# Order of the SBUF tensors inside the feed-forward scope that shares its bytes with the mixer scope

A Trainium2 kernel in raw Bass, reviewed for correctness before it was run.

## The reference

~~~python
import jax, jax.numpy as jnp
from jax import lax
import numpy as np
import math
D_MODEL = 1024
BATCH = 1
SEQ = 256
DEPTH = 2
HEAD_DIM = 64
ROPE_THETA = 10000.0
A_HEADS = 8
A_CONFIGS = ((128, 1), (512, 4), (2048, 16))
B_HEADS = 8
B_KV_HEADS = 2
B_WINDOW = 128
C_HEADS = 8
IDX_HEADS = 8
IDX_DIM = 64
TOPK_MAX = 256
QUERY_BLOCK = 128
BAND_BLOCK = 128
D_FF = 2816
LN_EPS = 1e-5
DN_ALPHA = (2 * DEPTH) ** 0.25
DN_BETA = (8 * DEPTH) ** -0.25
A_W = A_HEADS * HEAD_DIM
B_QW = B_HEADS * HEAD_DIM
B_KW = B_KV_HEADS * HEAD_DIM
C_W = C_HEADS * HEAD_DIM
IN_SIZES = (A_W, A_W, A_W,
            B_QW, B_KW, B_KW,
            C_W, HEAD_DIM, HEAD_DIM,
            IDX_HEADS * IDX_DIM, IDX_DIM, IDX_HEADS,
            D_MODEL, D_MODEL, D_MODEL)
D_IN = sum(IN_SIZES)
def layer_norm(x, g, b):
    xf = x.astype(jnp.float32)
    mu = xf.mean(-1, keepdims=True)
    var = jnp.square(xf - mu).mean(-1, keepdims=True)
    y = (xf - mu) * lax.rsqrt(var + LN_EPS)
    return (y * g.astype(jnp.float32) + b.astype(jnp.float32)).astype(x.dtype)
def rope_tables(positions, dim):
    inv = ROPE_THETA ** (-jnp.arange(0, dim, 2, dtype=jnp.float32) / dim)
    ang = positions.astype(jnp.float32)[..., None] * inv
    return jnp.cos(ang), jnp.sin(ang)
def apply_rope(t, cos, sin):
    tf = t.astype(jnp.float32)
    t1, t2 = jnp.split(tf, 2, axis=-1)
    c = cos[:, :, None, :]
    s = sin[:, :, None, :]
    return jnp.concatenate([t1 * c - t2 * s, t2 * c + t1 * s], axis=-1).astype(t.dtype)
def swiglu(x, w_in, w_out):
    gate, up = jnp.split(x @ w_in, 2, axis=-1)
    return (jax.nn.silu(gate) * up) @ w_out
def banded_attention(q, k, v, max_dist, sink=None):
    n, l, h, dh = q.shape
    g = k.shape[2]
    r = h // g
    blk = BAND_BLOCK
    nb = -(-l // blk)
    pad = nb * blk - l
    qp = jnp.pad(q, ((0, 0), (0, pad), (0, 0), (0, 0))).reshape(n, nb, blk, g, r, dh)
    def kv_blocks(t):
        tp = jnp.pad(t, ((0, 0), (blk, pad), (0, 0), (0, 0))).reshape(n, nb + 1, blk, g, dh)
        return jnp.concatenate([tp[:, :-1], tp[:, 1:]], axis=2)
    kb, vb = kv_blocks(k), kv_blocks(v)
    s = jnp.einsum('nbqgrd,nbkgd->nbgrqk', qp, kb, preferred_element_type=jnp.float32) * (dh ** -0.5)
    qi = jnp.arange(blk)[:, None]
    kj = jnp.arange(2 * blk)[None, :]
    dist = qi + blk - kj
    kpos = jnp.arange(nb)[:, None, None] * blk - blk + kj[None]
    valid = (dist >= 0) & (dist <= max_dist) & (kpos >= 0)
    s = jnp.where(valid[:, None, None], s, -jnp.inf)
    m = s.max(-1)
    if sink is not None:
        sk = sink.astype(jnp.float32).reshape(g, r)[:, :, None]
        m = jnp.maximum(m, sk)
    p = jnp.exp(s - m[..., None])
    den = p.sum(-1)
    if sink is not None:
        den = den + jnp.exp(sk - m)
    o = jnp.einsum('nbgrqk,nbkgd->nbqgrd', p.astype(v.dtype), vb, preferred_element_type=jnp.float32)
    o = o / den.transpose(0, 1, 4, 2, 3)[..., None]
    o = o.reshape(n, nb * blk, h, dh)[:, :l].astype(q.dtype)
    lse = (m + jnp.log(den)).transpose(0, 1, 4, 2, 3).reshape(n, nb * blk, h)[:, :l]
    return o, lse
def dilated_attention(q, k, v):
    b, s, h, dh = q.shape
    outs, lses = [], []
    for window, dil in A_CONFIGS:
        def fold(t):
            return t.reshape(b, s // dil, dil, h, dh).transpose(0, 2, 1, 3, 4).reshape(b * dil, s // dil, h, dh)
        o, lse = banded_attention(fold(q), fold(k), fold(v), window // dil)
        outs.append(o.reshape(b, dil, s // dil, h, dh).transpose(0, 2, 1, 3, 4).reshape(b, s, h, dh))
        lses.append(lse.reshape(b, dil, s // dil, h).transpose(0, 2, 1, 3).reshape(b, s, h))
    wts = jax.nn.softmax(jnp.stack(lses, 0), axis=0)
    o = jnp.einsum('cbsh,cbshd->bshd', wts, jnp.stack(outs, 0).astype(jnp.float32))
    return o.astype(q.dtype)
def dsa_attention(q, k, v, q_idx, k_idx, w_idx):
    b, s, h, dh = q.shape
    k_sel = min(TOPK_MAX, s // 4)
    nq = s // QUERY_BLOCK
    key_pos = jnp.arange(s)
    gather = jax.vmap(lambda t, ix: t[ix])
    def block(i):
        start = i * QUERY_BLOCK
        qb = lax.dynamic_slice_in_dim(q, start, QUERY_BLOCK, axis=1)
        qib = lax.dynamic_slice_in_dim(q_idx, start, QUERY_BLOCK, axis=1)
        wb = lax.dynamic_slice_in_dim(w_idx, start, QUERY_BLOCK, axis=1)
        qpos = start + jnp.arange(QUERY_BLOCK)
        causal = key_pos[None, :] <= qpos[:, None]
        dots = jnp.einsum('bqhd,bsd->bqhs', qib, k_idx, preferred_element_type=jnp.float32)
        score = jnp.einsum('bqhs,bqh->bqs', jax.nn.relu(dots), wb.astype(jnp.float32))
        score = jnp.where(causal[None], score, -jnp.inf)
        _, idx = lax.top_k(score, k_sel)
        sel_valid = idx <= qpos[None, :, None]
        kg = gather(k, idx)
        vg = gather(v, idx)
        att = jnp.einsum('bqhd,bqkd->bhqk', qb, kg, preferred_element_type=jnp.float32) * (dh ** -0.5)
        att = jnp.where(sel_valid[:, None], att, -jnp.inf)
        p = jax.nn.softmax(att, axis=-1)
        return jnp.einsum('bhqk,bqkd->bqhd', p.astype(v.dtype), vg,
                          preferred_element_type=jnp.float32).astype(q.dtype)
    out = lax.map(block, jnp.arange(nq))
    return out.transpose(1, 0, 2, 3, 4).reshape(b, s, h, dh)
def hybrid_mixer(x, cos, sin, w_in, sink_b, w_br_a, w_br_b, w_br_c, w_out):
    b, s, _ = x.shape
    proj = x @ w_in
    splits = [int(c) for c in np.cumsum(IN_SIZES)[:-1]]
    (qa, ka, va, qb, kb, vb, qc, kc, vc, qi, ki, wi, ga, gb, gc) = jnp.split(proj, splits, axis=-1)
    def heads(t, nh):
        return t.reshape(b, s, nh, -1)
    o_a = dilated_attention(apply_rope(heads(qa, A_HEADS), cos, sin),
                            apply_rope(heads(ka, A_HEADS), cos, sin),
                            heads(va, A_HEADS)).reshape(b, s, A_W)
    o_b, _ = banded_attention(apply_rope(heads(qb, B_HEADS), cos, sin),
                              apply_rope(heads(kb, B_KV_HEADS), cos, sin),
                              heads(vb, B_KV_HEADS), B_WINDOW - 1, sink_b)
    o_b = o_b.reshape(b, s, B_QW)
    o_c = dsa_attention(apply_rope(heads(qc, C_HEADS), cos, sin),
                        apply_rope(heads(kc, 1), cos, sin)[:, :, 0],
                        vc,
                        apply_rope(heads(qi, IDX_HEADS), cos, sin),
                        apply_rope(heads(ki, 1), cos, sin)[:, :, 0],
                        wi).reshape(b, s, C_W)
    merged = (jax.nn.sigmoid(ga) * (o_a @ w_br_a)
              + jax.nn.sigmoid(gb) * (o_b @ w_br_b)
              + jax.nn.sigmoid(gc) * (o_c @ w_br_c))
    return merged @ w_out
def first_inputs(seed: int = 0) -> dict:
    key = jax.random.key(seed)
    ks = jax.random.split(key, 16)
    f32 = jnp.float32
    def nrm(k, shape, scale):
        return jax.random.normal(k, shape, f32) * scale
    x = jax.random.normal(ks[0], (BATCH, SEQ, D_MODEL), f32)
    offs = jax.random.randint(ks[1], (BATCH, 1), 0, 4096, dtype=jnp.int32)
    positions = jnp.arange(SEQ, dtype=jnp.int32)[None, :] + offs
    return {
        "x": x,
        "positions": positions,
        "w_in": nrm(ks[2], (DEPTH, D_MODEL, D_IN), D_MODEL ** -0.5),
        "sink_b": nrm(ks[3], (DEPTH, B_HEADS), 0.5),
        "w_br_a": nrm(ks[4], (DEPTH, A_W, D_MODEL), A_W ** -0.5),
        "w_br_b": nrm(ks[5], (DEPTH, B_QW, D_MODEL), B_QW ** -0.5),
        "w_br_c": nrm(ks[6], (DEPTH, C_W, D_MODEL), C_W ** -0.5),
        "w_out": nrm(ks[7], (DEPTH, D_MODEL, D_MODEL), D_MODEL ** -0.5 * DN_BETA),
        "ffn1_in": nrm(ks[8], (DEPTH, D_MODEL, 2 * D_FF), D_MODEL ** -0.5),
        "ffn1_out": nrm(ks[9], (DEPTH, D_FF, D_MODEL), D_FF ** -0.5 * DN_BETA),
        "ffn2_in": nrm(ks[10], (DEPTH, D_MODEL, 2 * D_FF), D_MODEL ** -0.5),
        "ffn2_out": nrm(ks[11], (DEPTH, D_FF, D_MODEL), D_FF ** -0.5 * DN_BETA),
        "ln_g": 1.0 + nrm(ks[12], (DEPTH, 3, D_MODEL), 0.02),
        "ln_b": nrm(ks[13], (DEPTH, 3, D_MODEL), 0.02),
    }
def first_block(x, positions, w_in, sink_b, w_br_a, w_br_b, w_br_c, w_out,
              ffn1_in, ffn1_out, ffn2_in, ffn2_out, ln_g, ln_b):
    cos, sin = rope_tables(positions, HEAD_DIM)
    for l in range(DEPTH):
        x = layer_norm(DN_ALPHA * x + 0.5 * swiglu(x, ffn1_in[l], ffn1_out[l]), ln_g[l, 0], ln_b[l, 0])
        x = layer_norm(DN_ALPHA * x + hybrid_mixer(x, cos, sin, w_in[l], sink_b[l], w_br_a[l],
                                                   w_br_b[l], w_br_c[l], w_out[l]),
                       ln_g[l, 1], ln_b[l, 1])
        x = layer_norm(DN_ALPHA * x + 0.5 * swiglu(x, ffn2_in[l], ffn2_out[l]), ln_g[l, 2], ln_b[l, 2])
    return x
D_ATTN = D_MODEL // 2
ATTN_HEADS = D_ATTN // HEAD_DIM
Q_BLOCK = 128
D_CONV = D_MODEL // 4
CONV_K = 3
D_POOL = D_MODEL // 4
POOL_WINDOWS = (2, 4, 8, 16)
POOL_GROUPS = len(POOL_WINDOWS)
POOL_GROUP_DIM = D_POOL // POOL_GROUPS
POOL_OUT_DIM = D_MODEL // POOL_GROUPS
N_BRANCHES = 3
D_FF_2 = -(-8 * D_MODEL // (3 * 256)) * 256
EPS = 1e-6
IN_SIZES_2 = (D_ATTN, D_ATTN, D_ATTN, ATTN_HEADS, D_CONV, D_CONV, D_CONV, D_POOL, N_BRANCHES * D_MODEL)
D_IN_2 = sum(IN_SIZES_2)
IN_SPLITS = tuple(int(v) for v in np.cumsum(IN_SIZES_2)[:-1])
def rmsnorm(x, g):
    xf = x.astype(jnp.float32)
    y = xf * lax.rsqrt(jnp.mean(xf * xf, axis=-1, keepdims=True) + EPS)
    return (y * g.astype(jnp.float32)).astype(x.dtype)
def forgetting_attention(q, k, v, logf):
    S = q.shape[2]
    c = jnp.cumsum(logf, axis=-1)
    scale = HEAD_DIM ** -0.5
    outs = []
    for i in range(S // Q_BLOCK):
        q0, q1 = i * Q_BLOCK, (i + 1) * Q_BLOCK
        qb = q[:, :, q0:q1]
        kb = k[:, :, :q1]
        vb = v[:, :, :q1]
        logits = jnp.einsum('bhqd,bhkd->bhqk', qb, kb, preferred_element_type=jnp.float32) * scale
        logits = logits + (c[:, :, q0:q1, None] - c[:, :, None, :q1])
        causal = (q0 + jnp.arange(Q_BLOCK))[:, None] >= jnp.arange(q1)[None, :]
        logits = jnp.where(causal, logits, -jnp.inf)
        p = jax.nn.softmax(logits, axis=-1)
        outs.append(jnp.einsum('bhqk,bhkd->bhqd', p.astype(vb.dtype), vb))
    return jnp.concatenate(outs, axis=2)
def short_conv_mixer(u, b_gate, c_gate, w):
    S = u.shape[1]
    z = c_gate * u
    zp = jnp.pad(z, ((0, 0), (CONV_K - 1, 0), (0, 0)))
    conv = w[0] * zp[:, 0:S]
    for j in range(1, CONV_K):
        conv = conv + w[j] * zp[:, j:j + S]
    return b_gate * conv
def pooling_mixer(u, w_grp, scale):
    Bsz, S, _ = u.shape
    uf = u.astype(jnp.float32)
    cs = jnp.cumsum(uf, axis=1)
    t = jnp.arange(S, dtype=jnp.float32)
    groups = []
    for g, w in enumerate(POOL_WINDOWS):
        sl = slice(g * POOL_GROUP_DIM, (g + 1) * POOL_GROUP_DIM)
        csg = cs[:, :, sl]
        lagged = jnp.pad(csg[:, :S - w], ((0, 0), (w, 0), (0, 0)))
        counts = jnp.minimum(t + 1.0, float(w))[None, :, None]
        groups.append((csg - lagged) / counts - uf[:, :, sl])
    d = jnp.stack(groups, axis=2).astype(u.dtype)
    out = jnp.einsum('bsgc,gcd->bsgd', d, w_grp).reshape(Bsz, S, D_MODEL)
    return out * scale
def second_inputs(seed: int = 0) -> dict:
    key = jax.random.key(seed)
    ks = jax.random.split(key, 16)
    nrm = lambda k, shape, fan_in: jax.random.normal(k, shape, jnp.float32) * (fan_in ** -0.5)
    return {
        "x": jax.random.normal(ks[0], (BATCH, SEQ, D_MODEL), jnp.float32),
        "norm_mix_g": 1.0 + 0.02 * jax.random.normal(ks[1], (DEPTH, D_MODEL), jnp.float32),
        "w_in": nrm(ks[2], (DEPTH, D_MODEL, D_IN_2), D_MODEL),
        "forget_b": jax.random.uniform(ks[3], (DEPTH, ATTN_HEADS), jnp.float32, 2.0, 5.0),
        "q_norm_g": 1.0 + 0.02 * jax.random.normal(ks[4], (DEPTH, HEAD_DIM), jnp.float32),
        "k_norm_g": 1.0 + 0.02 * jax.random.normal(ks[5], (DEPTH, HEAD_DIM), jnp.float32),
        "w_attn_out": nrm(ks[6], (DEPTH, D_ATTN, D_MODEL), D_ATTN),
        "conv_w": nrm(ks[7], (DEPTH, CONV_K, D_CONV), CONV_K),
        "w_conv_out": nrm(ks[8], (DEPTH, D_CONV, D_MODEL), D_CONV),
        "pool_w": nrm(ks[9], (DEPTH, POOL_GROUPS, POOL_GROUP_DIM, POOL_OUT_DIM), POOL_GROUP_DIM),
        "pool_scale": 1.0 + 0.1 * jax.random.normal(ks[10], (DEPTH, D_MODEL), jnp.float32),
        "w_o": nrm(ks[11], (DEPTH, D_MODEL, D_MODEL), D_MODEL),
        "norm_ffn_g": 1.0 + 0.02 * jax.random.normal(ks[12], (DEPTH, D_MODEL), jnp.float32),
        "w_ffn_in": nrm(ks[13], (DEPTH, D_MODEL, 2 * D_FF_2), D_MODEL),
        "w_ffn_out": nrm(ks[14], (DEPTH, D_FF_2, D_MODEL), D_FF_2),
    }
def second_block(x, norm_mix_g, w_in, forget_b, q_norm_g, k_norm_g, w_attn_out, conv_w,
              w_conv_out, pool_w, pool_scale, w_o, norm_ffn_g, w_ffn_in, w_ffn_out):
    Bsz, S, _ = x.shape
    def heads(t):
        return t.reshape(Bsz, S, ATTN_HEADS, HEAD_DIM).transpose(0, 2, 1, 3)
    for l in range(DEPTH):
        h = rmsnorm(x, norm_mix_g[l])
        proj = h @ w_in[l]
        q, k, v, f_logit, cx, cb, cc, px, gate_logit = jnp.split(proj, IN_SPLITS, axis=-1)
        qh = rmsnorm(heads(q), q_norm_g[l])
        kh = rmsnorm(heads(k), k_norm_g[l])
        vh = heads(v)
        logf = jax.nn.log_sigmoid((f_logit + forget_b[l]).astype(jnp.float32)).transpose(0, 2, 1)
        a = forgetting_attention(qh, kh, vh, logf).transpose(0, 2, 1, 3).reshape(Bsz, S, D_ATTN)
        y_attn = a @ w_attn_out[l]
        y_conv = short_conv_mixer(cx, cb, cc, conv_w[l]) @ w_conv_out[l]
        y_pool = pooling_mixer(px, pool_w[l], pool_scale[l])
        g = jax.nn.sigmoid(gate_logit).reshape(Bsz, S, N_BRANCHES, D_MODEL)
        merged = g[:, :, 0] * y_attn + g[:, :, 1] * y_conv + g[:, :, 2] * y_pool
        x = x + merged @ w_o[l]
        h = rmsnorm(x, norm_ffn_g[l])
        gt, up = jnp.split(h @ w_ffn_in[l], 2, axis=-1)
        x = x + (jax.nn.silu(gt) * up) @ w_ffn_out[l]
    return x
def setup_inputs(seed=0):
    out = dict(first_inputs(seed))
    for name, value in second_inputs(seed + 1).items():
        if name != "x":
            out[name + "_2"] = value
    return out
def reference(
    x, positions, w_in, sink_b, w_br_a, w_br_b, w_br_c, w_out, ffn1_in, ffn1_out, ffn2_in,
    ffn2_out, ln_g, ln_b, norm_mix_g_2, w_in_2, forget_b_2, q_norm_g_2, k_norm_g_2,
    w_attn_out_2, conv_w_2, w_conv_out_2, pool_w_2, pool_scale_2, w_o_2, norm_ffn_g_2,
    w_ffn_in_2, w_ffn_out_2,
):
    x = first_block(
        x, positions, w_in, sink_b, w_br_a, w_br_b, w_br_c, w_out, ffn1_in, ffn1_out, ffn2_in,
        ffn2_out, ln_g, ln_b,
    )
    return second_block(
        x, norm_mix_g_2, w_in_2, forget_b_2, q_norm_g_2, k_norm_g_2, w_attn_out_2, conv_w_2,
        w_conv_out_2, pool_w_2, pool_scale_2, w_o_2, norm_ffn_g_2, w_ffn_in_2, w_ffn_out_2,
    )
_drawn_inputs = setup_inputs
def setup_inputs(seed=0):
    import zlib
    import numpy as np
    out = dict(_drawn_inputs(seed))
    spreads = {}
    factors = {'sink_b': 8.0, 'q_norm_g_2': 8.0, 'k_norm_g_2': 8.0, 'norm_ffn_g_2': 2.988}
    for name, (base, spread) in spreads.items():
        noise = np.random.default_rng([zlib.crc32(name.encode()), seed]).standard_normal(out[name].shape)
        drawn = base * np.exp(spread * noise) if base else spread * noise
        out[name] = __import__('jax').numpy.asarray(drawn.astype(out[name].dtype))
    for name, factor in factors.items():
        out[name] = (out[name] * factor).astype(out[name].dtype)
    return out
~~~

## The kernel before

This version passed the check below.

Parts that the change does not touch are left out, as marked.

~~~python
from contextlib import ExitStack
import numpy as np
import concourse.bass as bass
from concourse import mybir
F32 = mybir.dt.float32
F32R = mybir.dt.float32r
I32 = mybir.dt.int32
ALU = mybir.AluOpType
ACT = mybir.ActivationFunctionType
AX = mybir.AxisListType.X
P = 128
SEQ, DM, LAYERS = 256, 1024, 2
TT = SEQ // P
KT = DM // P
HD = 64
HEADS = 8
DFF = 2816
PANEL = 512
FJ = DFF // 256
RING = 3
CH = 2048
DN_ALPHA = float((2 * LAYERS) ** 0.25)
LN_EPS, RMS_EPS = 1e-5, 1e-6
TOPK = 64
LAG = 16
SCALE = HD ** -0.5
MASKED = -1e30
TAKEN = -3e38
MAGIC = 12582912.0
EXTRA = RING
PHASES = ["ffn", "mix1", "ffn"] * LAYERS + ["mix2", "ffn"] * LAYERS
PH2 = 3 * LAYERS
CHUNKS = {"ffn": 3 * FJ, "mix1": 36, "mix2": 30}
BASE = [sum(CHUNKS[kind] for kind in PHASES[:ph]) for ph in range(len(PHASES) + 1)]
G = [base // RING for base in BASE]
FFNS = [ph for ph, kind in enumerate(PHASES) if kind == "ffn"]
ACC_BEFORE = [sum(3 if kind == "ffn" else 2 for kind in PHASES[:ph]) for ph in range(len(PHASES))]
QA, KA, VA, QB, KB, VB, QC, KC, VC, QI, KI, WI, GATES1 = (
    0, 512, 1024, 1536, 2048, 2176, 2304, 2816, 2880, 2944, 3456, 3520, 3528)
NARROW = [(KB, 128), (KC, 64), (KI, 64), (VB, 128), (VC, 64), (WI, 8)]
MISC_W = sum(n for _, n in NARROW)
Q2, K2, V2, F2, CX2, CC2, GATES2 = 0, 512, 1024, 1536, 1544, 2056, 2568
def two_pi_parts():
    rest, parts = 2 * np.pi, []
    for _ in range(4):
        step = 2.0 ** (np.floor(np.log2(rest)) - 7)
        part = np.floor(rest / step) * step
        parts.append(float(part))
        rest -= part
    return parts + [float(rest)]
def shape_constants():
    t = np.arange(P)[:, None] + P
    s = np.arange(SEQ)[None, :]
    dist = t - s
    count = (dist <= 128) + 0 * dist + (dist % 4 == 0) + (dist % 16 == 0)
    count = np.where(dist >= 0, count, 0)
    mask_a = np.where(count > 0, np.log(np.maximum(count, 1)), MASKED)
    mask_b = np.where((dist >= 0) & (dist <= 127), 0.0, MASKED)
    causal = np.where(dist >= 0, 0.0, MASKED)
    up_to = (np.arange(P)[:, None] <= np.arange(SEQ)[None, :]).astype(np.float32)
    inv = 10000.0 ** (-np.arange(0, HD, 2) / HD)
    wide = np.concatenate(
        [np.eye(P), np.broadcast_to(np.concatenate([inv, inv]), (P, HD)), mask_a, mask_b, causal, up_to], 1)
    pool = np.zeros((P, 2, SEQ))
    for ch in range(2):
        for half in range(2):
            w = (2, 4, 8, 16)[2 * ch + half]
            pool[64 * half:64 * half + 64, ch] = 1.0 / np.minimum(np.arange(SEQ) + 1.0, w)
    return {"c_wide": wide.astype(np.float32), "c_pool": pool.astype(np.float32)}
def narrow_columns(w_in):
    return np.concatenate([np.asarray(w_in)[:, :, c:c + n] for c, n in NARROW], 2)
def transposed_input(x):
    return np.asarray(x)[0].T.reshape(KT, P, SEQ).transpose(1, 0, 2)
def build_program(nc, d, out):
    with ExitStack() as ctx:
        def sem(name):
            return ctx.enter_context(nc.semaphore(name))
        def sb(name, shape, dt=F32, scope=ctx):
            return scope.enter_context(nc.sbuf_tensor(name, shape, dt))
        def bank(name):
            return ctx.enter_context(nc.psum_tensor(name, [P, PANEL], F32))
        A = [bank("bankA0"), bank("bankA1")]
        O = [bank(f"bankO{i}") for i in range(4)]
        T = [bank("bankT0"), bank("bankT1")]
        w_hi = sb("w_hi", [P, RING + 1, CH], F32R)
        w_lo = sb("w_lo", [P, RING + 1, CH], F32R)
        xT = sb("xT", [P, 2, KT, SEQ], F32R)
        xT_hi, xT_lo = xT[:, 0, :, :], xT[:, 1, :, :]
        with ExitStack() as down:
            hT_hi = sb("hT_hi", [P, 2, SEQ], F32R, scope=down)
            hT_lo = sb("hT_lo", [P, 2, SEQ], F32R, scope=down)
            last_hi = sb("last_hi", [P, 2, SEQ], F32R, scope=down)
            last_lo = sb("last_lo", [P, 2, SEQ], F32R, scope=down)
            mid_hi = sb("mid_hi", [P, 2, SEQ], F32R, scope=down)
            mid_lo = sb("mid_lo", [P, 2, SEQ], F32R, scope=down)
            late_hi = sb("late_hi", [P, CH], F32R, scope=down)
            late_lo = sb("late_lo", [P, CH], F32R, scope=down)
        oT_hi = {"B": sb("oT_hiB", [P, 4, SEQ], F32R)}
        oT_lo = {"B": sb("oT_loB", [P, 4, SEQ], F32R)}
        with ExitStack() as channels:
            conv_hi = sb("conv_hi", [P, 2, SEQ], F32R, scope=channels)
            conv_lo = sb("conv_lo", [P, 2, SEQ], F32R, scope=channels)
            pool_hi = sb("pool_hi", [P, 2, SEQ], F32R, scope=channels)
            pool_lo = sb("pool_lo", [P, 2, SEQ], F32R, scope=channels)
            z_pad = sb("z_pad", [P, 2, 2 + SEQ], scope=channels)
            run_b = sb("run_b", [P, 2, LAG + SEQ], scope=channels)
            inv_count = sb("inv_count", [P, 2, SEQ], scope=channels)
            conv_taps = sb("conv_taps", [P, 2, 3], scope=channels)
            wf_raw = sb("wf_raw", [P, KT, HEADS], scope=channels)
            wf = sb("wf", [P, KT, 2 * HEADS], F32R, scope=channels)
            qk_gain = sb("qk_gain", [P, 2, HD], scope=channels)
            forget = sb("forget", [P, 4, TT, HEADS], scope=channels)
        oT_hi["C"] = sb("oT_hiC", [P, 4, SEQ], F32R)
        oT_lo["C"] = sb("oT_loC", [P, 4, SEQ], F32R)
        with ExitStack() as early:
            ka_T = sb("ka_T", [P, 4, SEQ], scope=early)
            rope_tmp = sb("rope_tmp", [P, PANEL], scope=early)
        oT_hi["A"] = sb("oT_hiA", [P, 4, SEQ], F32R)
        oT_lo["A"] = sb("oT_loA", [P, 4, SEQ], F32R)
        pT = sb("pT", [P, CH])
        w_raw = sb("w_raw", [P, RING, CH])
        with ExitStack() as first:
            first_hi = sb("first_hi", [P, CH], F32R, scope=first)
            first_lo = sb("first_lo", [P, CH], F32R, scope=first)
        qi_T = sb("qi_T", [P, 4, SEQ])
        qc_T = sb("qc_T", [P, 4, SEQ])
        kx_T = sb("kx_T", [P, 4, SEQ])
        va = sb("va", [P, TT, 512])
        sink = sb("sink", [P, HEADS])
        x = sb("x", [P, TT, DM])
        wide = sb("wide", [P, 128 + 4 * SEQ + HD])
        ident = wide[:, 0:P]
        inv_freq = wide[:, P:P + HD]
        mask_a, mask_b, causal, up_to = (wide[:, P + HD + i * SEQ:P + HD + (i + 1) * SEQ] for i in range(4))
        cos = sb("cos", [P, TT, HD])
        sin = sb("sin", [P, TT, HD])
        stats = sb("stats", [P, TT, 2, 6])
        mean_var = sb("mean_var", [P, TT, 2])
        var_eps = sb("var_eps", [P, TT, 16])
        rstd = sb("rstd", [P, TT, 16])
        sum_sq = sb("sum_sq", [P, TT, 8])
        qk_var = sb("qk_var", [P, 2, TT, HEADS])
        qk_rstd = sb("qk_rstd", [P, 2, TT, HEADS])
        minus_half = sb("minus_half", [P, 16])
        pos_i = sb("pos_i", [P, TT], I32)
        pos_f = sb("pos_f", [P, TT])
        with ExitStack() as ff:
            gb = sb("gb", [P, 2, DM], scope=ff)
            h_sb = sb("h_sb", [P, 512], scope=ff)
            th_sb = sb("th_sb", [P, 512], scope=ff)
            hn = sb("hn", [P, TT, DM], scope=ff)
            mix_gain = sb("mix_gain", [P, DM], scope=ff)
            spare_hi = sb("spare_hi", [P, CH], F32R, scope=ff)
            spare_lo = sb("spare_lo", [P, CH], F32R, scope=ff)
            own_hi = sb("own_hi", [P, CH], F32R, scope=ff)
            own_lo = sb("own_lo", [P, CH], F32R, scope=ff)
        with ExitStack() as mx:
            q_raw = sb("q_raw", [P, TT, PANEL], scope=mx)
            rope_out = sb("rope_out", [P, TT, PANEL], scope=mx)
            S_sb = sb("S_sb", [P, 6, PANEL], scope=mx)
            merged = S_sb[:, 0:4, :].rearrange("p (t n) c -> p t (n c)", t=TT)
            misc = sb("misc", [P, TT, MISC_W], scope=mx)
            gates = sb("gates", [P, TT, 3 * DM], scope=mx)
            bias_c = sb("bias_c", [P, TT, SEQ], scope=mx)
            max8 = sb("max8", [P, TT, 8], scope=mx)
            nmax = sb("nmax", [P, TT, 3, HEADS], scope=mx)
            rsum = sb("rsum", [P, TT, 3, HEADS], scope=mx)
            rinv = sb("rinv", [P, TT, HEADS], scope=mx)
            sinkm = sb("sinkm", [P, TT, HEADS], scope=mx)
            tmp = sb("tmp", [P, PANEL], scope=mx)
            qb_T = sb("qb_T", [P, 4, SEQ], scope=mx)
        q2_T, k2_T = qi_T, qc_T
        oT_hi["D"], oT_lo["D"] = oT_hi["B"], oT_lo["B"]
        cx_sb, cb_sb = qb_T[:, 0:2, :], qb_T[:, 2:4, :]
        u_pad = misc[:].rearrange("p t c -> p (t c)")[:, 0:2 * (LAG + SEQ)].rearrange("p (c s) -> p c s", c=2)
        kx_flat = kx_T[:].rearrange("p a b -> p (a b)")
        run_a = kx_flat[:, 0:2 * (LAG + SEQ)].rearrange("p (c s) -> p c s", c=2)
        neg_cT = kx_flat[:, 2 * (LAG + SEQ):2 * (LAG + SEQ) + SEQ]
        window_d = bias_c
        forget_T = tmp[0:2 * HEADS, :]
        logf_wide = pT[:, 0:2 * P].rearrange("p (t c) -> p t c", t=TT)
        ang = pT[:, 0:TT * HD].rearrange("p (t e) -> p t e", t=TT)
        turns = pT[:, TT * HD:2 * TT * HD].rearrange("p (t e) -> p t e", t=TT)
        relu = pT[:, 0:1024].rearrange("p (b c) -> p b c", b=2)
        qa_T = qi_T
        xT_raw = hn[:].rearrange("p t c -> p (t c)").rearrange("p (k s) -> p k s", k=KT)
        addend = [tmp[:], pT[:, 3 * PANEL:4 * PANEL]]
        consts_loaded = sem("consts_loaded")
        masks_loaded = sem("masks_loaded")
        waits_met = sem("waits_met")
        x_loaded = sem("x_loaded")
        ones_set = sem("ones_set")
        xT_loaded = [sem(f"xT_loaded{part}") for part in range(4)]
        part_loaded = [sem(f"part_loaded{i}") for i in range(7)]
        part_hi = sem("part_hi")
        part_lo = sem("part_lo")
        pos_loaded = sem("pos_loaded")
        setup = sem("setup")
        setup_act = sem("setup_act")
        half_set = sem("half_set")
        raw_loaded = [sem(f"raw_loaded{i}") for i in range(RING)]
        hi_done = sem("hi_done")
        lo_done = sem("lo_done")
        chunk_used = sem("chunk_used")
        x_ready = sem("x_ready")
        xT_psum = sem("xT_psum")
        xT_hi_done = sem("xT_hi_done")
        xT_lo_done = sem("xT_lo_done")
        gu_ready = sem("gu_ready")
        th_ready = sem("th_ready")
        t1_done = sem("t1_done")
        h_ready = sem("h_ready")
        hT_psum = sem("hT_psum")
        hT_hi_done = sem("hT_hi_done")
        hT_lo_done = sem("hT_lo_done")
        acc_ready = sem("acc_ready")
        ln_step = [sem(f"ln_step{tok}") for tok in range(TT)]
        var_ready = sem("var_ready")
        rstd_ready = sem("rstd_ready")
        gb_loaded = sem("gb_loaded")
        stored = sem("stored")
        sink_loaded = sem("sink_loaded")
        rope_step = sem("rope_step")
        rope_done = sem("rope_done")
        acc_step = sem("acc_step")
        smax_step = sem("smax_step")
        sink_exp = sem("sink_exp")
        merge_step = sem("merge_step")
        hn_ready = sem("hn_ready")
        row_sq = [sem(f"row_sq{tok}") for tok in range(TT)]
        gain_loaded = sem("gain_loaded")
        small_loaded = sem("small_loaded")
        scale_loaded = sem("scale_loaded")
        qk_step = sem("qk_step")
        qk_var_ready = sem("qk_var_ready")
        qk_rstd_ready = sem("qk_rstd_ready")
        qk_half = sem("qk_half")
        qk_done = sem("qk_done")
        wf_hi_done = sem("wf_hi_done")
        wf_lo_done = sem("wf_lo_done")
        f_step = sem("f_step")
        f_exp = sem("f_exp")
        conv_step = sem("conv_step")
        conv_hi_done = sem("conv_hi_done")
        conv_lo_done = sem("conv_lo_done")
        pool_step = sem("pool_step")
        pool_made = sem("pool_made")
        pool_hi_done = sem("pool_hi_done")
        pool_lo_done = sem("pool_lo_done")
        scaled = sem("scaled")
        pads_set = sem("pads_set")
        pool_half = sem("pool_half")
        class Mixer:
            def __init__(self, tag, jobs, order, total, last_chunk, ready_no):
                self.ticket = {job: k for k, job in enumerate(jobs)}
                self.uses = [sum(k % 4 == b for k in range(len(jobs))) for b in range(4)]
                self.order, self.total, self.last_chunk, self.ready_no = order, total, last_chunk, ready_no
                self.panels = len(ready_no)
                self.m_uses = [(total + 1) // 2, total // 2]
                self.splits = 2 * len(order) + 4
                self.recips = 2 * len(order) + 2 * ("B" in order)
                self.attn = 6 * len(order)
                self.panel_ready = sem(tag + "panel_ready")
                self.m_free = [[sem(f"{tag}m_free{p}{t}") for t in range(TT)] for p in range(2)]
                self.w_ready = [sem(f"{tag}w_ready{b}") for b in range(4)]
                self.w_free = [sem(f"{tag}w_free{b}") for b in range(4)]
                self.smax = sem(tag + "smax")
                self.exp_done = sem(tag + "exp_done")
                self.p_ready = sem(tag + "p_ready")
                self.rinv_step = sem(tag + "rinv_step")
                self.split_hi = sem(tag + "split_hi")
            def small(self, job):
                k = self.ticket[job]
                return k % 4, SMALL[k % 4], k // 4
        def loaded(g, i):
            return g * 32 + 32 * (i // RING + 1)
        def steady(eng):
            eng.sem_inc(waits_met, 1)
        def chunk_no(g, i):
            return g * RING + (i + 1)
        W_HI = [w_hi[:, i, :] for i in range(RING + 1)] + [first_hi[:, :], late_hi[:, :], spare_hi[:, :], own_hi[:, :]]
        W_LO = [w_lo[:, i, :] for i in range(RING + 1)] + [first_lo[:, :], late_lo[:, :], spare_lo[:, :], own_lo[:, :]]
        FIRST, LATE, SPARE, OWN = RING + 1, RING + 2, RING + 3, RING + 4
        OWN_SLOT = {"ffn": {0: EXTRA, 1: FIRST, 25: SPARE, 28: LATE, 30: OWN},
                    "mix1": {0: EXTRA, 1: FIRST, 35: LATE}, "mix2": {0: EXTRA, 1: FIRST, 29: LATE}}
        LAST_BRANCH = {"mix1": 31, "mix2": 25}
        def used_count(ph, i):
            return BASE[ph] + i + 1 + RING
        slots, freed_by, in_ring = {}, {}, []
        for ph, kind in enumerate(PHASES):
            for i in range(CHUNKS[kind]):
                if i in OWN_SLOT[kind]:
                    slots[ph, i] = OWN_SLOT[kind][i]
                    if i < 2 and ph:
                        freed_by[ph, i] = used_count(ph - 1, i)
                    elif kind != "ffn" and i > 1:
                        freed_by[ph, i] = used_count(ph, LAST_BRANCH[kind])
                else:
                    slots[ph, i] = len(in_ring) % RING
                    if len(in_ring) >= RING:
                        freed_by[ph, i] = used_count(*in_ring[-RING])
                    in_ring.append((ph, i))
        def slot(ph, i):
            return slots[ph, i]
        def wait_slot(act, ph, i, used):
            if used is not None:
                act.wait_ge(chunk_used, used)
            elif (ph, i) in freed_by:
                act.wait_ge(chunk_used, freed_by[ph, i])
        def sp_chunk(sp, g, i, pieces):
            sp.wait_ge(lo_done, chunk_no(g, i))
            steady(sp)
            for dst, src in pieces:
                sp.dma_start(dst, src).then_inc(raw_loaded[i % RING], 16)
        def halves(i, src, width=PANEL):
            v = w_raw[:, i % RING, :].rearrange("p (t c) -> p t c", t=4)
            return [(v[:, 0:2, 0:width], src[:, 0:2, :]), (v[:, 2:4, 0:width], src[:, 2:4, :])]
        def act_split(act, ph, g, i, n=CH, used=None):
            act.wait_ge(raw_loaded[i % RING], loaded(g, i))
            wait_slot(act, ph, i, used)
            act.activation(cut(W_HI[slot(ph, i)], n), cut(w_raw[:, i % RING, :], n), ACT.Copy).then_inc(hi_done, 1)
        def cut(v, n):
            if n == MISC_W:
                return v.rearrange("p (t c) -> p t c", t=4)[:, :, 0:n]
            return v[:, 0:n]
        PARTS = [(h, t * PANEL, (t + 1) * PANEL) for h in range(2) for t in range(4)] + [(2, 0, CH // 2), (2, CH // 2, CH)]
        EARLY_PARTS = [0, 1, 2, 4, 5, 6, 8]
        def act_part(act, i):
            h, lo, hi = PARTS[i]
            if i in EARLY_PARTS:
                act.wait_ge(part_loaded[EARLY_PARTS.index(i)], 32 if h == 2 else 16)
            else:
                act.wait_ge(raw_loaded[h], 32)
            act.activation(W_HI[slot(0, h)][:, lo:hi], w_raw[:, h, lo:hi], ACT.Copy).then_inc(part_hi if i in EARLY_PARTS else hi_done, 1)
        def dve_part(dve, i):
            h, lo, hi = PARTS[i]
            if i in EARLY_PARTS:
                dve.wait_ge(part_hi, EARLY_PARTS.index(i) + 1)
            else:
                dve.wait_ge(hi_done, h + 1)
            dve.tensor_tensor(W_LO[slot(0, h)][:, lo:hi], w_raw[:, h, lo:hi], W_HI[slot(0, h)][:, lo:hi].bitcast(F32),
                              ALU.subtract).then_inc(part_lo if i in EARLY_PARTS else lo_done, 1)
        def dve_split(dve, ph, g, i, n=CH):
            dve.wait_ge(hi_done, chunk_no(g, i))
            dve.tensor_tensor(cut(W_LO[slot(ph, i)], n), cut(w_raw[:, i % RING, :], n), cut(W_HI[slot(ph, i)], n).bitcast(F32),
                              ALU.subtract).then_inc(lo_done, 1)
        def three(pe, dst, hi, lo, whi, wlo, start, stop):
            pe.matmul(dst, hi, whi, start=start, stop=False, skip_group_check=True)
            pe.matmul(dst, hi, wlo, start=False, stop=False, skip_group_check=True)
            return pe.matmul(dst, lo, whi, start=False, stop=stop, skip_group_check=True)
        def pe_part(pe, at, dst, tok, k0, nk, first, last, hiT, loT, n=PANEL, col=0, pitch=PANEL):
            for t in range(nk):
                c = t * pitch + col
                mm = three(pe, dst[:, 0:n], hiT[:, k0 + t, tok * P:(tok + 1) * P],
                           loT[:, k0 + t, tok * P:(tok + 1) * P],
                           W_HI[at][:, c:c + n], W_LO[at][:, c:c + n],
# ... lines 357 to 485 left out
        H_STEPS = 2 * FJ
        HT_STEPS = FJ + 1
# ... lines 488 to 737 left out
        FFN_BANKS, MIX_BANKS = [O[0:2], O[2:4]], [[O[0], A[0]], [O[1], A[1]]]
        LN_STEPS = 7
# ... lines 740 to 792 left out
        SMALL = [O[2], O[3], T[0], T[1]]
        ROPES = 6
# ... lines 795 to 813 left out
        ORDER = "BCA"
        BRANCH_PANELS = [(13 + i, "BCA"[i % 3], i // 3) for i in range(6)]
        Q_OF = {"A": qa_T, "B": qb_T, "C": qc_T}
        UNITS = [(0, (0, 2, 4, 6)), (0, (1, 3, 5, 7)), (1, (0, 2)), (1, (1, 3)), (1, (4, 6)), (1, (5, 7))]
# ... lines 818 to 828 left out
        POOL_CHUNK, CONV_CHUNK, ATTN_CHUNK, WO_CHUNK = 18, 19, 24, 26
# ... lines 830 to 833 left out
        GATES_AT = {5: 4, 6: 5, 7: 2, 8: 3, 13: 0, 14: 1}
# ... lines 835 to 838 left out
        SMALL_LOADS = 7
        def sp_mix1(sp, ph, l):
            g = G[ph]
            M = M1
# ... lines 843 to 968 left out
        def pe_mix1(pe, ph, l):
            g = G[ph]
            M = M1
# ... lines 972 to 1104 left out
        def act_mix1(act, ph, l, prefetch):
            g = G[ph]
            M = M1
# ... lines 1108 to 1181 left out
        def pool_mix1(pool, l):
            M = M1
# ... lines 1184 to 1219 left out
        ROPE_STEPS = ROPES * TT * 3 + TT
        ACC_UNIT = [4, 8, 10, 12, 14, 16]
        ACC_STEPS = 16 + 2 * (2 * 8) + 2 * 2
# ... lines 1223 to 1278 left out
        def dve_mix1(dve, ph, l, prefetch):
            g = G[ph]
            M = M1
# ... lines 1282 to 1470 left out
        def pe_mix2(pe, ph, l):
            g = G[ph]
            M = M2
# ... lines 1474 to 1603 left out
        def act_mix2(act, ph, l, prefetch):
            g = G[ph]
            M = M2
# ... lines 1607 to 1667 left out
        PADS = 3
        POOL_STEPS = 7
        def pool_mix2(pool, ph, l):
            M = M2
# ... lines 1672 to 1722 left out
        F_STEPS = 6
        CONV_STEPS = 8
        def dve_mix2(dve, ph, l, prefetch):
            g = G[ph]
            M = M2
# ... lines 1728 to 1889 left out
        ANGLE = 20
        CO_ANGLE = ANGLE + 3
        LAST = len(PHASES) - 1
# ... lines 1893 to 1896 left out
        def act_first_split(act, ph, h):
            if ph <= LAST:
                act_split(act, ph, G[ph], h, MISC_W if PHASES[ph] == "mix1" else CH)
        def dve_first_split(dve, ph, h):
            if ph <= LAST:
                dve_split(dve, ph, G[ph], h, MISC_W if PHASES[ph] == "mix1" else CH)
        def act_entry(act, ph):
            if ph >= PH2:
# ... lines 1905 to 2072 left out
INPUTS = ("x", "positions", "w_in", "sink_b", "w_br_a", "w_br_b", "w_br_c", "w_out", "ffn1_in", "ffn1_out",
# ... lines 2074 to 2076 left out
def kernel(**inputs):
# ... lines 2078 to 2081 left out
    for name, value in [(name, inputs[name]) for name in INPUTS] + list(shape_constants().items()) + [("c_xT", transposed_input(inputs["x"]))] + [
# ... lines 2083 to 2085 left out
        d[name] = nc.dram_tensor(f"in_{name}_dram", a.shape, mybir.dt.from_np(a.dtype), kind="ExternalInput").ap()
    out = nc.dram_tensor("out_0_dram", (1, SEQ, DM), F32, kind="ExternalOutput").ap()
# ... lines 2088 to 2091 left out
~~~

## The change

The feed-forward scope `ff` and the mixer scope `mx` occupy the same SBUF bytes at different times. The change puts the extra split-weight slots `spare_*` and `own_*` at the start of `ff`, and moves `gb`, `h_sb`, `th_sb`, `hn` and `mix_gain` behind them. Sizes, instructions, semaphores and the slot tables stay as they are. Each feed-forward tensor simply overlays a different part of the mixer's working set.

~~~diff
--- before.py
+++ after.py
@@ -144,17 +144,17 @@
         minus_half = sb("minus_half", [P, 16])
         pos_i = sb("pos_i", [P, TT], I32)
         pos_f = sb("pos_f", [P, TT])
         with ExitStack() as ff:
+            spare_hi = sb("spare_hi", [P, CH], F32R, scope=ff)
+            spare_lo = sb("spare_lo", [P, CH], F32R, scope=ff)
+            own_hi = sb("own_hi", [P, CH], F32R, scope=ff)
+            own_lo = sb("own_lo", [P, CH], F32R, scope=ff)
             gb = sb("gb", [P, 2, DM], scope=ff)
             h_sb = sb("h_sb", [P, 512], scope=ff)
             th_sb = sb("th_sb", [P, 512], scope=ff)
             hn = sb("hn", [P, TT, DM], scope=ff)
             mix_gain = sb("mix_gain", [P, DM], scope=ff)
-            spare_hi = sb("spare_hi", [P, CH], F32R, scope=ff)
-            spare_lo = sb("spare_lo", [P, CH], F32R, scope=ff)
-            own_hi = sb("own_hi", [P, CH], F32R, scope=ff)
-            own_lo = sb("own_lo", [P, CH], F32R, scope=ff)
         with ExitStack() as mx:
             q_raw = sb("q_raw", [P, TT, PANEL], scope=mx)
             rope_out = sb("rope_out", [P, TT, PANEL], scope=mx)
             S_sb = sb("S_sb", [P, 6, PANEL], scope=mx)
~~~

## The check

The check is the build for the chip, then a run in the instruction-level simulator with its race detector on. The run must end, and the outputs must be finite and agree with the reference within bounds. The ways it can end:

A. it passes
B. a data race: two accesses to the same memory (SBUF, PSUM or DRAM) that nothing orders, a PSUM bank conflict among them
C. a semaphore race: a wait that different increments can meet, or an increment or clear that is not ordered with a wait and can change what the wait sees
D. deadlock or hang: instructions wait on each other for ever, whether the build finds the cycle, the simulator stops, or the run times out
E. NaN or inf turns up in an output or on the way
F. wrong values: finite, but they differ from the reference by more than the check allows
G. a read of memory that was never written or still holds another tile's data, or an access out of bounds
H. the build refuses the kernel: no space, an operand or instruction that the hardware rules do not allow, or a check of the builder such as low-precision accumulation
I. the chip stops the program with an error

## The review, before the run

`ff` closes before `mx` opens, so both scopes start at the same address. The only thing the change alters is which `ff` tensor shares bytes with which `mx` tensor. Offsets below are bytes per partition from that address.

**Mixer side, unchanged.**
- `q_raw` 0–4096, `rope_out` 4096–8192, `S_sb` 8192–20480, `misc` 20480–24128.
- `gates` 24128–48704, `bias_c` 48704–50752, small statistics up to 51328.
- `tmp` 51328–53376, `qb_T` 53376–57472.

**Feed-forward side before.**
- `gb` 0–8192, exactly `q_raw` plus `rope_out`.
- `h_sb`, `th_sb` and `hn` 8192–20480, exactly `S_sb`.
- `mix_gain` 20480–24576, over `misc` and the first 448 bytes of `gates`.
- `spare_*` and `own_*` 24576–57344, over `gates` through `qb_T`.

**Feed-forward side after.**
- `spare_hi` over `q_raw` and `rope_out`; `spare_lo` over `S_sb` panels 0–3.
- `own_hi` over `S_sb` panels 4–5, `misc` and 448 bytes of `gates`; `own_lo` over `gates`.
- `gb` 32768–40960, `h_sb` and `th_sb` up to 45056, all inside `gates`.
- `hn` 45056–53248, over the end of `gates`, `bias_c`, the statistics and most of `tmp`.
- `mix_gain` 53248–57344, over the end of `tmp` and `qb_T`.

**Space.** The totals are still 57344 against 57472 bytes, so the build is unaffected. All starts are 4-byte aligned.

**`spare` and `own`.** They are written by `act_split` and `dve_split` for feed-forward chunks 25 and 30. No `freed_by` entry covers them, so order comes from the phase structure. Those splits come deep in the phase, after mixer results have passed through PE and the normalisation. In the other direction, PE should finish reading them before the projections that fill `q_raw`, `S_sb` and `misc`. The `u_pad` pads in `misc` now meet `own_hi`. They previously had to wait for readers of `mix_gain`, which follow the feed-forward accumulation. This looks safe.

**`h_sb`, `th_sb`, `hn`.** They are working buffers of a feed-forward phase or of its entry normalisation. The last readers of `gates` and `tmp` precede the output projection that produces the new `x`. In `mix2`, `hn` is transposed before projections can fill `gates`, `tmp` or `bias_c`. This looks safe.

**`gb`.** This tensor does not live only in feed-forward phases. The first block also normalises after `mix1`, with `ln_g[l, 1]` and `ln_b[l, 1]`. The gain and bias must therefore arrive by DMA while `mix1` is running, or stall its end.

In the old layout that load only had to follow the last rope read of `q_raw` and `rope_out`, which die near the middle of the phase. In the new layout it lands on bytes 8640–16832 of `gates`. That is token 0 from column 2160 and token 1 up to column 1136.

These columns are live much later. `BRANCH_PANELS` runs B, C, A, and `LAST_BRANCH` puts the last branch at chunk 31 of 36. Token 0 columns 2160–3071 belong to the C gate. Token 1 columns 0–1135 are the whole A gate and the start of the B gate. A is merged last.

SP's general pacing, `sp.wait_ge(lo_done, chunk_no(g, i))`, concerns weight splitting, which runs ahead of use. It does not order this DMA after the merge that reads `gates`. An explicit wait on the merges would, and the old aliasing gave no reason for one. The change adds no wait. The `gb` DMA and the `gates` accesses are then unordered, which is a data race; without the detector it would corrupt the sigmoid gates.

The same question holds in `mix2` if the next feed-forward gain goes into `gb`. `GATES_AT` fills gates 0 and 1 as late as panels 13 and 14, long after q and k are consumed.

**What could save it.** The load lines are among those left out. If the load already waits for the last merge or for the output projection, the move is harmless in `mix1`. That would expose a 1 MiB broadcast load just before the normalisation, which is unlikely in a kernel this heavily prefetched.

**Least trusted place:** the `gb` load issued during `mix1`, now over live `gates`.

No semaphore count changes, so C and D are remote. The data involved is finite, so E is remote, and G is likely remote too.

A 16%, B 74%, C 1%, D 1%, E 1%, F 5%, G 1%, H 1%, I 0%.

Forecast: B

## The result

The version failed with a data race.

~~~text
RaceCondition: Single-core race (core 0)
WRITE(gb) without proper synchronization with prior op READ(gates) which is DVE instruction #319, but this WRITE is only synchronized with DVE instructions through #317. The current op is SDMA packets on HWDGE queue of SP (qSPDynamicHW) engines 0,1,2,3,4,5,6,7,8,9,10,11,12,13,14,15 (#147 on engine 0).
Prior Instruction I-11992 : DVE TensorScalarPtr wait:S[chunk_used]>=63 out=[dt.float32@S_sb_set+1024:[[3072, 128], [1, 512]]] in=[dt.float32@gates_set+4096:[[6144, 128], [1, 512]], 1, dt.float32@bankO1_set:[[512, 128], [1, 512]]] op0=AluOpType.add reverse0=False op1=AluOpType.mult reverse1=False apply_transpose=False is_tensor_scalar_addr=False is_scalar_tensor_tensor=True is_tensor_tensor_scan=False negate_second_output=False  update:S[m1_m_free11]++1
Current Instruction I-327 :  SP DMACopy out=[dt.float32@gb_set+1024:[[2048, 128], [1, 1024]]] in=[dt.float32@in_ln_b_dram_set+1024:[[0, 128], [1, 1024]]] queue=qSPDynamicHW mode=Copy oob_is_err=True cce_op=AluOpType.bypass single_packet=False ant_dge_precooked=True  update:S[gb_loaded]+=16
~~~

## The repair

A later version passed the same check. Against the failing version:

~~~diff
--- before.py
+++ after.py
@@ -139,23 +139,23 @@
         var_eps = sb("var_eps", [P, TT, 16])
         rstd = sb("rstd", [P, TT, 16])
         sum_sq = sb("sum_sq", [P, TT, 8])
         qk_var = sb("qk_var", [P, 2, TT, HEADS])
         qk_rstd = sb("qk_rstd", [P, 2, TT, HEADS])
         minus_half = sb("minus_half", [P, 16])
         pos_i = sb("pos_i", [P, TT], I32)
         pos_f = sb("pos_f", [P, TT])
         with ExitStack() as ff:
+            gb = sb("gb", [P, 2, DM], scope=ff)
             spare_hi = sb("spare_hi", [P, CH], F32R, scope=ff)
             spare_lo = sb("spare_lo", [P, CH], F32R, scope=ff)
             own_hi = sb("own_hi", [P, CH], F32R, scope=ff)
             own_lo = sb("own_lo", [P, CH], F32R, scope=ff)
-            gb = sb("gb", [P, 2, DM], scope=ff)
             h_sb = sb("h_sb", [P, 512], scope=ff)
             th_sb = sb("th_sb", [P, 512], scope=ff)
             hn = sb("hn", [P, TT, DM], scope=ff)
             mix_gain = sb("mix_gain", [P, DM], scope=ff)
         with ExitStack() as mx:
             q_raw = sb("q_raw", [P, TT, PANEL], scope=mx)
             rope_out = sb("rope_out", [P, TT, PANEL], scope=mx)
             S_sb = sb("S_sb", [P, 6, PANEL], scope=mx)
             merged = S_sb[:, 0:4, :].rearrange("p (t n) c -> p t (n c)", t=TT)
~~~

## Which parts matter

Each of these was run through the same check:

- only the part of the repair at lines 148 to 148 (from `spare_hi = sb("spare_hi", [P, CH], F32R, scope=ff)`) of the failing version: was refused by the build ("ValueError: Tensor name 'gb' already used (TensorDebugInfo(tensor_name='gb', format='NHC', shape=VecI64([128, 2, 1024]))) /   line 2089, in kernel: build_program(nc, d, out) /   line 153, in build_program: gb = sb("gb", [P, 2, DM], scope=ff)")

## Why

`ff` closes before `mx` opens, so `gb = sb("gb", [P, 2, DM], scope=ff)` shares bytes with whichever mixer tensor has the same offset. Its load is issued while the mixer phase is running. Before the change `gb` came first in `ff` and covered exactly `q_raw` and `rope_out`. The change put four tensors of 8192 bytes per partition in front of it, which moved it to bytes 32768–40960 of the shared region. `gates` occupies bytes 24128–48704, so all of `gb` lies on `gates`.

The message agrees with this arithmetic. The write is `gb_set+1024` for 1024 elements, the second half of `gb`, filled from `in_ln_b_dram_set+1024`. That source is row 1 of layer 0, the bias for the normalisation after the first `mix1`. It covers bytes 36864–40960.

The read is `gates_set+4096` for 512 elements, which is token 1, columns 1024–1535. It covers bytes 24128 + 16384 = 40512 to 42560. The two ranges share 448 bytes, or columns 1024–1135 of token 1.

The reading instruction is a branch merge. It adds 1 to the gate, multiplies by `bankO1` and writes the third panel of `S_sb`, which is `merged` for token 1. It waits for `chunk_used` to reach 63. By `BASE[ph] + i + 1 + RING` with a base of 33, that is chunk 26 of `mix1`. `LAST_BRANCH` puts the last branch at chunk 31 and there are six branch panels, so chunk 26 is the first branch panel, B.

The load's waits cover DVE only through #317, and this merge is #319. The later C and A merges follow it if DVE takes the panels in the order of `BRANCH_PANELS`. The A merges read token 1 columns 112–1023 under this write. The C gate columns of token 0 from 2160 lie under the gain half of `gb`, whose waits the message does not show.

The part of the repair that removes the fault moves the `gb` line back to the front of `ff`. `gb` is again at bytes 0–8192, over `q_raw` and `rope_out`, and shares no byte with `gates`. The waits the load already has were enough for those tensors before, and the whole check passes again. This is a cure, because the overlap is gone and the checker has not merely been quieted.

The `+` line and the `-` line are one move. The `+` line run alone was refused with `Tensor name 'gb' already used`, so that run says nothing about the race.

`spare_*` and `own_*` move up by 8192 bytes as a consequence. `h_sb`, `th_sb`, `hn` and `mix_gain` keep the addresses they had in the failing version. Their new overlaps with `gates`, `bias_c`, `tmp` and `qb_T` are therefore accepted by the check, and they did not cause the failure.

Keeping the failing order and making SP wait for the last merge before the `gb` load should also order the two accesses, provided the wait stands behind every weight load on SP that those merges need, since SP would otherwise wait for work it has not yet fed (not run). It would delay the load towards the normalisation that needs it.

The evidence does not show which wait yields #317, because the load code is left out. It also does not show whether the gain half, or any `gb` load in `mix2` or the second layer, would have raced, since the run stopped at the first report.

## On a chip

Yes, it could do harm: the DMA may put normalisation biases over gate values that DVE has not yet read, and the merges would then use them without any error. This rests on the overlap worked out from the code and on the Trainium skill's big-picture architecture page, which calls unsynchronised access to the same memory a real hazard; no chip run shows how the timing would fall.

## The review in hindsight

The forecast was right, with the right tensor, DMA and region. The deciding step was to ask which `ff` tensor is written while `mx` is still live: "This tensor does not live only in feed-forward phases." The offsets followed, and "token 1 up to column 1136" is exactly the edge on which the reported read falls.

One emphasis differs from the report, though it was sound. The review leaned on "A is merged last" and on chunk 31. The reported conflict is the token 1 merge of the first branch panel, B at chunk 26, which meets `gb` in only 112 columns of token 1. The review had listed "the start of the B gate" but did not follow it to the earliest reader. `BRANCH_PANELS` and `LAST_BRANCH` show that B comes first.

The claim that the load "only had to follow the last rope read" is an inference about lines left out. The tool shows its order reaching DVE #317, two instructions short of the merge.

## What to carry to other kernels

When two scopes share SBUF bytes, the order of their declarations decides which accesses the waits have to order. After any reorder, work out the byte ranges again and list which tensor of the other scope each one now covers. Look first at tensors written by a DMA that is prefetched across a phase boundary, and check its existing waits against every earlier read and write of the new neighbours, on each engine. A pass with the old neighbour says nothing about the new one.
